# A change to a kernel

A Trainium2 kernel in raw Bass. Each change is traced through the code before it is run; then its result is given, and at the end why.

## The inputs

From the reference program:

~~~python
D_MODEL = 1024
BATCH = 1
SEQ = 256
DEPTH = 2
N_MIXERS = 2
N_LAYERS_A = (DEPTH + 1) // 2
N_LAYERS_B = DEPTH // 2
A_HEADS = 4
A_QK_DIM = D_MODEL // (2 * A_HEADS)
A_V_DIM = D_MODEL // A_HEADS
A_CHUNK = 128
A_HQ = A_HEADS * A_QK_DIM
A_HV = A_HEADS * A_V_DIM
A_IN_COLS = 2 * A_HQ + 2 * A_HV + 2 * A_HEADS
B_HEADS = 8
B_HEAD_DIM = D_MODEL // (2 * B_HEADS)
B_V_DIM = 2 * B_HEAD_DIM
B_ROT_DIM = B_HEAD_DIM // 4
ROPE_THETA = 500000.0
Q_BLOCK = 128
B_IN_COLS = 3 * D_MODEL
N_EXPERTS = 16
N_GROUPS = 4
EXPERTS_PER_GROUP = N_EXPERTS // N_GROUPS
TOP_K = 2
D_EXPERT = 512
MOE_BLOCK = 128
EPS = 1e-6
RW_HEADS = 8
RW_HEAD = 64
RW_DIM = RW_HEADS * RW_HEAD
RW_LORA_W = 64
RW_LORA_A = 64
RW_LORA_G = 128
RW_SPLITS = [RW_DIM, 2 * RW_DIM, 3 * RW_DIM, 3 * RW_DIM + RW_LORA_W,
             3 * RW_DIM + RW_LORA_W + RW_LORA_A]
SG_GROUPS = 4
SG_CHUNK = 128
SG_GROUP_DIM = 128
SG_DIM = SG_GROUPS * SG_GROUP_DIM
AB_IN_DIM = AB_SHIFT_DIM + 2 * SG_DIM
MLA_HEADS = 16
def setup_inputs(seed=0):
    out = dict(first_inputs(seed))
    for name, value in second_inputs(seed + 1).items():
        if name != "x":
            out[name + "_2"] = value
    return out
def setup_inputs(seed=0):
    import zlib
    import numpy as np
    out = dict(_drawn_inputs(seed))
    spreads = {}
    factors = {'a_h_norm': 3.146,
     'b_q_norm': 5.425,
     'b_k_norm': 7.773,
     'b_lam_k1': 2.699,
     'b_lam_k2': 3.351,
     'b_o_norm': 3.678,
     'rw_w2_2': 8.0,
     'rw_a0_2': 2.877,
     'rw_k_k_2': 8.0,
     'rw_k_a_2': 4.887,
     'rw_gn_g_2': 8.0,
     'rw_gn_b_2': 7.707,
     'sg_ln_g_2': 8.0,
     'sg_ln_b_2': 8.0,
     'sg_b_2': 2.749,
     'mla_q_norm_2': 8.0,
     'mla_kv_norm_2': 8.0,
     'moe_b_group_2': 8.0,
     'moe_b_expert_2': 8.0}
    for name, (base, spread) in spreads.items():
        noise = np.random.default_rng([zlib.crc32(name.encode()), seed]).standard_normal(out[name].shape)
        drawn = base * np.exp(spread * noise) if base else spread * noise
        out[name] = jnp.asarray(drawn.astype(out[name].dtype))
    for name, factor in factors.items():
        out[name] = (out[name] * factor).astype(out[name].dtype)
    return out
~~~

## The kernel

This version passes the check below. Parts that the changes do not touch are left out, as marked.

~~~python
from contextlib import ExitStack, contextmanager
import math
import numpy as np
import concourse.bass as bass
from concourse import mybir
F32 = mybir.dt.float32
I32 = mybir.dt.int32
ALU = mybir.AluOpType
ACT = mybir.ActivationFunctionType
AX_X = mybir.AxisListType.X
P = 128
D = 1024
KT = D // P
S = 256
# ... lines 15 to 76 left out
    names, at, parts = {}, 0, []
# ... lines 78 to 108 left out
def stage(nc, tag, names):
    names = names.split()
    with ExitStack() as held:
        sems = [held.enter_context(nc.semaphore(f"{tag}_{n}", num=STAGE_SEM0 + i)) for i, n in enumerate(names)]
# ... lines 113 to 115 left out
def linker(eng, sem):
    count = [0]
    def link(ins):
        count[0] += 1
        ins.then_inc(sem, 1)
        eng.wait_ge(sem, count[0])
    return link
def marker(eng, sem):
# ... lines 124 to 128 left out
    def need(mark_no):
        eng.wait_ge(sem, mark_no)
# ... lines 131 to 133 left out
class Chip:
# ... lines 135 to 140 left out
        self.H = sb("H", [P, KT, S])
        self.big = sb("scratch", [P, NBUF * BUF])
        self.B = [self.big[:, i * BUF:(i + 1) * BUF] for i in range(NBUF)]
        self.PS = ctx.enter_context(nc.psum_tensor("PS", [P, 8, BANK], F32))
        self.vec = sb("vec", [P, NVEC])
        self.mod = sb("mod", [P, 96])
# ... lines 147 to 151 left out
        self.ada_ones = sb("ada_ones", [P, 63])
        self.ident = sb("ident", [P, P])
        self.ones = sb("ones", [P, P])
# ... lines 155 to 159 left out
        self.plan = []
        self.used = 0
    def v(self, name, j=0, w=1):
        at, _ = VCOL[name]
        return self.vec[:, at + j:at + j + w]
    def const(self, name):
        at, w = self.cnames[name]
        return self.consts[:, at:at + w]
    def row(self, name, j=0, w=None):
        at, ww = RCOL[name]
        w = ww if w is None else w
        return self.t["rows"][0:1, at + j:at + j + w].to_broadcast([P, w])
    def unit(self, u):
        _, a, b = self.plan[u].shape
        return self.ring[:, u % RING, 0:a * b].rearrange("p (a b) -> p a b", b=b)
    def loaded(self, eng, u):
        eng.wait_ge(self.slot_loaded[u % RING], 16 * (u // RING + 1))
    def freed(self, u):
        return self.slot_free[u % RING]
    def load(self, sp, v):
        if v >= len(self.plan):
            return
        if v >= RING:
            sp.wait_ge(self.slot_free[v % RING], v // RING)
        sp.dma_start(self.unit(v), self.plan[v]).then_inc(self.slot_loaded[v % RING], 16)
    def refill(self, sp, u0, n):
        for u in range(u0, u0 + n):
            self.load(sp, u + RING)
def w_units(w, widths=None):
    k, n = w.shape
    v = w.rearrange("(k p) n -> p k n", p=P)
    out, at = [], 0
    widths = widths or [min(SLOT // (k // P), n)] * (n // min(SLOT // (k // P), n))
    for b in widths:
        out.append(v[:, :, at:at + b])
        at += b
# ... lines 196 to 202 stand in the diff
    for i, (u, _, _, _) in enumerate(tiles):
        if u is not None:
            last_of[u] = i
    with stage(nc, tag, "chain summed evicted late_evicted aside reply landed") as (
            block, chain, summed, evicted, late_evicted, aside, reply, landed):
        @block.sync
        def _(sp):
            for dst, src in loads:
                sp.dma_start(dst, src).then_inc(landed, 16)
            C.refill(sp, u0, units)
            if loads:
                sp.wait_ge(landed, 16 * len(loads))
        def gone(eng, i):
            if i in late:
                eng.wait_ge(late_evicted, sum(j in late for j in range(i + 1)))
            else:
                eng.wait_ge(evicted, sum(j not in late for j in range(i + 1)))
        @block.tensor
        def _(pe):
            seen = -1
            for i, (u, pairs, M, N) in enumerate(tiles):
                if i in tensor_at:
                    tensor_at[i](pe, aside, reply)
# ... lines 226 to 228 left out
                if i >= nb:
                    gone(pe, i - nb)
                if late.get(i) is not None:
                    gone(pe, late[i]) if late[i] >= 0 else pe.wait_ge(aside, -late[i])
                for k, (lhsT, rhs) in enumerate(pairs):
# ... lines 234 to 241 stand in the diff
                    continue
                eng.wait_ge(summed, i + 1)
# ... lines 244 to 249 stand in the diff
                evictions(act)
        else:
            @block.vector
            def _(dve):
                evictions(dve)
        if late or vector:
            @block.vector
            def _(dve):
                link = linker(dve, chain)
                if vector:
                    vector(dve, link, evicted, aside, reply, landed)
                for i in sorted(late):
                    dve.wait_ge(summed, i + 1)
                    late_evict(link, i, C.PS[0:tiles[i][2], i % nb, 0:tiles[i][3]]).then_inc(late_evicted, 1)
                if vector_end:
                    vector_end(dve, link, evicted)
    C.used += units
def cm_tiles(C, u, x, cols=None, m=P, kt=KT, at=0):
    w = C.unit(C.used + u)
    cols = cols or w.shape[2] - at
    return [(u, [(w[:, k, at + j * m:at + (j + 1) * m], x[:, k, :]) for k in range(kt)], m, S)
            for j in range(cols // m)]
def tm_tiles(C, u, x, kt=KT, cols=slice(None)):
    w = C.unit(C.used + u)
    return [(u, [(x[:, k, tt * P:(tt + 1) * P], w[:, k, cols]) for k in range(kt)], P, w[:, 0, cols].free_size())
            for tt in range(TT)]
def norm(C, tag, src, groups, per, mat, n, eps, sq, out, post=None, affine=None, center=None, floor=None,
# ... lines 277 to 286 left out
    with stage(nc, tag, "chain made mean_sum centered squared square_sum logged root scaled landed") as (
# ... lines 288 to 290 left out
        if loads:
            @block.sync
            def _(sp):
                for dst, s in loads:
                    sp.dma_start(dst, s).then_inc(landed, 16)
                sp.wait_ge(landed, 16 * len(loads))
        @block.vector
        def _(dve):
# ... lines 299 to 315 left out
            for b in range(banks):
                dve.wait_ge(root, b + 1)
# ... lines 318 to 325 left out
                for k in range(per):
                    nc.vector.scalar_tensor_tensor(affine[0][:, k, :], x[:, k, :], affine[1][:, k:k + 1], out[:, 0, :],
                                                   ALU.mult, ALU.mult).then_inc(scaled, 1)
        @block.scalar
        def _(act):
            for b in range(banks):
                for i in range(steps):
# ... lines 333 to 337 left out
                    nc.scalar.activation(sq[:, j:j + step, :], x[:, j:j + step, :], ACT.Square).then_inc(squared, 1)
            warm(C, ACT.Sqrt if by_root else ACT.Ln)
            for b in range(banks):
                o, total = out[:, b * gb:b * gb + gb, :], sums[:, b * gb:b * gb + gb, :]
                act.wait_ge(square_sum, b + 1)
# ... lines 343 to 345 left out
            if not by_root:
                for b in range(banks):
                    o = out[:, b * gb:b * gb + gb, :]
                    act.wait_ge(logged, b + 1)
                    nc.scalar.activation(o, o, ACT.Exp, scale=-0.5).then_inc(root, 1)
            if affine is not None:
                dst, _, bias = affine
                for k in range(per):
                    act.wait_ge(scaled, k + 1)
                    nc.scalar.activation(dst[:, k, :], dst[:, k, :], ACT.Identity, bias=bias[:, k:k + 1])
        @block.tensor
        def _(pe):
# ... lines 358 to 366 left out
            for b in range(banks):
                for g in range(b * gb, b * gb + gb):
                    for j in range(per):
                        tile = g * per + j
                        if tile % step == 0:
                            pe.wait_ge(squared, tile // step + 1)
                        last = nc.tensor.matmul(sums[:, g, :], mat, sq[:, tile, :],
                                                start=(j == 0), stop=(j == per - 1))
                last.then_inc(square_sum, 1)
def modulated_norm(C, tag, gain, shift, scale, loads=(), before=None):
# ... lines 377 to 384 left out
def layer_norm(C, tag, src, g, b, loads=(), before=None):
    norm(C, tag, src, 1, KT, C.ones[:, :], D, LN_EPS_COL, C.B[1], C.B[3][:, 0:S].unsqueeze(1),
         affine=(C.X[:, :, :], g, b), center=C.B[2], loads=loads, before=before)
ADA_BANK = 7
def ada_start(C):
    nc = C.nc
    with stage(nc, "ada_start", "silu cleared") as (block, silu, cleared):
        @block.scalar
        def _(act):
            nc.scalar.activation(C.small[:, 8:16], C.v("c", 0, 8), ACT.Silu).then_inc(silu, 1)
        @block.vector
        def _(dve):
            nc.vector.memset(C.ada_ones[:, :], 0.0).then_inc(cleared, 1)
            nc.vector.memset(C.ada_win[:, :, :], 0.0).then_inc(cleared, 1)
            dve.wait_ge(silu, 1)
            dve.wait_ge(cleared, 2)
            nc.vector.memset(C.ada_ones[:, 31:32], 1.0)
            nc.vector.tensor_copy(C.ada_win[:, :, 31:32], C.small[:, 8:16].unsqueeze(2))
def ada_unit(C, pe, at, u, last_u=23):
    C.loaded(pe, at)
    w = C.unit(at)
    for k in range(2):
        for g in range(4):
            last = C.nc.tensor.matmul(C.PS[32 * g:32 * g + 32, ADA_BANK, :], C.ada_win[:, 2 * g + k, 31 - u:63 - u],
                                      w[:, 2 * g + k, :], start=(k == 0 and (u == 0 or u == 12 and g > 0)), stop=(u == last_u and k == 1))
    last.then_inc(C.freed(at), 1)
def ada_fold(C, dve, link, at, acc):
    C.loaded(dve, at)
    w = C.unit(at)
    for k in range(KT):
        c = C.small[:, 8 + k:9 + k]
        last = C.nc.vector.tensor_scalar(acc, w[:, k, :], c, None, ALU.mult) if k == 0 else \
            C.nc.vector.scalar_tensor_tensor(acc, w[:, k, :], c, acc, ALU.mult, ALU.add)
# ... lines 418 to 423 stand in the diff
    rows = C.B[8][:, 512:1024]
    with stage(nc, tag, "chain summed taken turned") as (block, chain, summed, taken, turned):
        if units:
            @block.sync
            def _(sp):
                C.refill(sp, u0, units)
        @block.scalar
        def _(act):
            act.wait_ge(summed, 1)
            nc.scalar.copy(rows, C.PS[:, ADA_BANK, :]).then_inc(taken, 1)
        @block.tensor
        def _(pe):
            for u in range(units):
                ada_unit(C, pe, u0 + u, first + u, first + units - 1)
            nc.tensor.transpose(C.PS[:, 0, 0:P], C.ident[:, :], C.ident[:, :]).then_inc(summed, 1)
            pe.wait_ge(taken, 1)
            for j in range(4):
                last = nc.tensor.transpose(C.PS[:, 1, j * P:(j + 1) * P], rows[:, j * P:(j + 1) * P], C.ident[:, :])
            last.then_inc(turned, 1)
        @block.vector
        def _(dve):
            link = linker(dve, chain)
            dve.wait_ge(turned, 1)
            got = C.PS[:, 1, :].rearrange("p (j g u) -> p u j g", g=4, u=32)[:, first:first + n]
            m = C.mod[:, 4 * first:4 * (first + n)]
            link(nc.vector.tensor_reduce(m.rearrange("p (u j) -> p u j", j=4), got, AX_X, ALU.add))
            nc.vector.tensor_tensor(m, m, C.v("b_ada", 4 * first, 4 * n), ALU.add)
    C.used += units
def add_residual(C, gate):
    def evict(dve, i, ps):
        return C.nc.vector.scalar_tensor_tensor(C.X[:, i, :], ps, gate[:, i:i + 1], C.X[:, i, :], ALU.mult, ALU.add)
    return evict
def add_alpha(C, dst):
    def evict(dve, i, ps):
        return C.nc.vector.scalar_tensor_tensor(dst[:, i, :], C.X[:, i, :], ALPHA, ps, ALU.mult, ALU.add)
    return evict
def attention(C, tag, items, scale, causal, maps, scores, values, combine, buf, mask):
# ... lines 461 to 464 left out
    E = [buf[:, i * W:(i + 1) * W].rearrange("p (m k) -> p m k", m=maps) for i in range(4)]
    at = 4 * W
# ... lines 467 to 471 left out
    first = ((0, 1, 6, 7), (0, 6))[maps - 1]
    ahead = len(first)
    bank = lambda i, w0, w1: C.PS[:, first[i % ahead]:first[i % ahead] + maps, w0:w1]
    with stage(nc, tag, "chain scored limit expd probs transposed probs_T pv_done out") as (
# ... lines 476 to 546 left out
        def _(act):
            warm(C, ACT.Exp)
            for i in range(n + 4):
# ... lines 550 to 564 left out
                if i < n:
# ... lines 566 to 568 left out
                    for m in range(maps):
                        last = nc.scalar.activation(E[i % 4][:, m, 0:nks[i] * P], C.PS[:, first[i % ahead] + m, 0:nks[i] * P],
# ... lines 571 to 575 left out
def mlstm_loads(C):
    t, misc = C.t, C.B[4]
    return [(misc[:, 0:64].rearrange("p (k n) -> p k n", n=8),
             t["a_w_in"].rearrange("(k p) n -> p k n", p=P)[:, :, 3072:3080]),
            (misc[0:4, 64:64 + 512].rearrange("p (h m) -> p h m", h=4),
# ... lines 581 to 586 stand in the diff
    V = C.B[1].rearrange("p (t v) -> p t v", t=TT)
    O = tiles3(C.B[2])
    NUM = tiles3(C.B[3])
# ... lines 590 to 597 left out
    at = [i for i, x in enumerate(ML_UNITS) if x == "w"]
    tiles = cm_tiles(C, at[0], C.H) + cm_tiles(C, at[1], C.H) + tm_tiles(C, at[2], C.H) + tm_tiles(C, at[3], C.H) \
        + cm_tiles(C, at[4], C.H) + cm_tiles(C, at[5], C.H) \
        + [(None, [(wg[:, k, 4 * g:4 * g + 4], C.H[:, k, :]) for k in range(KT)], 4, S) for g in range(2)]
    def evict(act, i, ps):
# ... lines 603 to 612 left out
    fold_at = [C.used + i for i, x in enumerate(ML_UNITS) if x == "a"]
    FOLD = [C.B[7][:, i * 512:(i + 1) * 512] for i in range(2)]
    def fold(dve, link, evicted, aside, reply, landed):
        for n, at in enumerate(fold_at):
            if n >= 2:
                dve.wait_ge(reply, n - 1)
# ... lines 619 to 634 stand in the diff
            link = linker(dve, chain)
            link(nc.vector.memset(ones4, 1.0))
            link(nc.vector.scalar_tensor_tensor(tmp, gf, -1.0, gf, ALU.mult, ALU.max))
            dve.sem_inc(abs_z, 1)
# ... lines 639 to 642 left out
            dve.sem_inc(u_ready, 1)
# ... lines 644 to 648 left out
            dve.sem_inc(u_ready, 1)
        @block.scalar
        def _(act):
            act.wait_ge(abs_z, 1)
            nc.scalar.activation(tmp, tmp, ACT.Exp, scale=-1.0).then_inc(log1p, 1)
            act.wait_ge(log1p, 1)
# ... lines 655 to 667 stand in the diff
            last.then_inc(u_T, 1)
    Dm = [tiles3(C.B[6], 2 * i, 2) for i in range(2)]
    Wm = [tiles3(C.B[6], 4 + 2 * i, 2) for i in range(2)]
    r = C.B[7][:, 0:S]
# ... lines 672 to 680 stand in the diff
                if h >= 2:
                    pe.wait_ge(taken, h - 1)
                nc.tensor.matmul(C.PS[:, h % 2, 0:S], sel[:, h, :], negm, start=True, stop=True)
# ... lines 684 to 686 left out
                                            Q[:, h, :], start=True, stop=True)
                last.then_inc(scored, 1)
            start(0)
# ... lines 690 to 697 stand in the diff
                w = Wm[h % 2]
                for st in range(TT):
                    nc.tensor.matmul(C.PS[:, 4, 0:S], C.ones[:, :], w[:, st, :], start=(st == 0), stop=(st == 1))
# ... lines 701 to 706 left out
        def _(dve):
            link = linker(dve, chain)
# ... lines 709 to 715 left out
            for h in range(4):
# ... lines 717 to 731 left out
                link(nc.vector.tensor_tensor(NUM[:, 2 * h:2 * h + 2, :], C.PS[:, 5:7, 0:S],
                                             r.unsqueeze(1).to_broadcast([P, 2, S]), ALU.mult))
                dve.sem_inc(taken, 1)
        @block.scalar
        def _(act):
# ... lines 737 to 744 stand in the diff
            last = nc.vector.scalar_tensor_tensor(NUM[:, j, :], NUM[:, j, :], C.v("a_h_norm", j), R4[:, j // 2, :],
                                                  ALU.mult, ALU.mult)
# ... lines 747 to 754 stand in the diff
            (m[:, 1536:1792].bitcast(I32), C.t["positions"].to_broadcast([P, S])), (m[:, 1792:2048], C.row("lam"))]
def diff_attention(C):
    nc = C.nc
# ... lines 758 to 760 left out
    m = C.B[9]
    rot, mask, inv = m[:, 0:P], m[:, P:2 * P], m[:, 256:257]
    cos, sin, ang, k = (m[:, 512 + i * S:512 + (i + 1) * S] for i in range(4))
# ... lines 764 to 770 stand in the diff
        if i < 16:
            return nc.scalar.copy(K_[:, i - 8, :], ps)
        a, tt = divmod(i - 16, 2)
# ... lines 774 to 778 left out
    def tables(dve, link, aside):
# ... lines 780 to 792 left out
        dve.sem_inc(aside, 1)
        dve.wait_ge(aside, 2)
        nc.vector.tensor_scalar(lam[:, 4:5], lam[:, 2:3], lam[:, 3:4], LAM_INIT, ALU.subtract, ALU.add)
        nc.vector.tensor_scalar(C.small[:, 24:25], C.v("b_o_norm"), 1.0 - LAM_INIT, None, ALU.mult)
    def sines(act, aside):
        act.wait_ge(aside, 1)
        nc.scalar.activation(sin, ang, ACT.Sin)
        nc.scalar.activation(cos, k, ACT.Sin)
        nc.scalar.activation(lam[:, 2:4], lam[:, 0:2], ACT.Exp).then_inc(aside, 1)
    R8 = tiles3(C.B[6])
    chunks = []
    for n, (X, gain) in enumerate(((Q, C.v("b_q_norm")), (K_, C.v("b_k_norm")))):
        SQ, RT = tiles3(C.B[4 + n]), tiles3(C.B[6 + n])
        chunks += [(X[:, j:j + 2, :], gain, SQ[:, j:j + 2, :], RT[:, j:j + 2, :]) for j in range(0, KT, 2)]
# ... lines 807 to 815 stand in the diff
            act.wait_ge(square_sum, c + 1)
            nc.scalar.activation(chunks[c][3], two(4 + c % 2), ACT.Ln, bias=C.small[:, EPS_COL:EPS_COL + 1],
                                 scale=1.0 / 64).then_inc(logged, 1)
        def inverse_roots(act, cs):
            for c in cs:
                act.wait_ge(logged, c + 1)
                nc.scalar.activation(chunks[c][3], chunks[c][3], ACT.Exp, scale=-0.5).then_inc(root, 1)
        def scalar_part(i):
            def f(act, aside, evicted):
                if i == 2:
                    sines(act, aside)
                if i % 2 == 0 and i <= 16:
                    act.wait_ge(evicted, i)
                    square(i // 2 - 1)
                if i % 2 and 3 <= i:
                    log(act, (i - 3) // 2)
                if i == 10:
                    inverse_roots(act, range(4))
                if i == 17:
                    inverse_roots(act, range(4, 8))
# ... lines 836 to 841 stand in the diff
                    if c >= 2:
                        pe.wait_ge(logged, c - 1)
                    nc.tensor.matmul(two(4 + c % 2), C.ones64[:, :], chunks[c][2], start=True, stop=True).then_inc(square_sum, 1)
                for c in {12: (0,), 13: (1,), 14: (2,), 15: (3,), 18: (4, 5), 19: (6, 7)}.get(i, ()):
                    pe.wait_ge(normed, c + 1)
                    if c >= 2:
                        pe.wait_ge(roped, c - 1)
                    nc.tensor.matmul(two(6 + c % 2), rot, chunks[c][0], start=True, stop=True).then_inc(turned, 1)
# ... lines 850 to 856 stand in the diff
                    nc.vector.scalar_tensor_tensor(x, x, gain, r, ALU.mult, ALU.mult).then_inc(normed, 1)
                    dve.wait_ge(normed, c + 1)
                    nc.vector.tensor_tensor(r, x, wide(cos), ALU.mult).then_inc(scaled, 1)
                for c in cs:
                    x, _, tmp, r = chunks[c]
                    dve.wait_ge(turned, c + 1)
# ... lines 863 to 869 stand in the diff
              lambda h, kb: [(V[:, kb, h * P:(h + 1) * P], P, 0)],
              (lambda h, qb: O[:, h:h + 1, qb * P:(qb + 1) * P], lam[:, 4:5]), C.big[:, 5 * BUF:7 * BUF], mask)
    def post(link, b):
        o = O[:, 2 * b:2 * b + 2, :]
        nc.vector.scalar_tensor_tensor(o, o, C.small[:, 24:25], R8[:, 2 * b:2 * b + 2, :], ALU.mult, ALU.mult)
    norm(C, "da_on", O, 8, 1, C.ones[:, :], P, EPS_COL, C.B[4], R8, post)
    project(C, "da_out", cm_tiles(C, 0, O) + cm_tiles(C, 1, O), 2, add_residual(C, C.mod[:, 64:72]), on="dve")
# ... lines 877 to 880 left out
def mla(C):
# ... lines 882 to 885 left out
    CQ, CKV = tiles3(C.B[5], 0, 2), tiles3(C.B[5], 2, 2)
# ... lines 887 to 892 left out
    tiles = cm_tiles(C, 0, C.X) + cm_tiles(C, 1, C.X, m=96)
    def evict(act, i, ps):
# ... lines 895 to 902 left out
    both = tiles3(C.B[5], 0, 4)
# ... lines 904 to 907 left out
    tiles = cm_tiles(C, 0, CQ, m=96, kt=2)
# ... lines 909 to 923 left out
    def evict(act, i, ps):
# ... lines 925 to 933 left out
    order = sorted(late)
# ... lines 935 to 961 left out
def cross_attention(C, tag, src, gain, bias):
# ... lines 963 to 967 left out
    tiles = cm_tiles(C, 0, M) + cm_tiles(C, 1, M) + tm_tiles(C, 2, M) + tm_tiles(C, 3, M)
    first_q = len(tiles)
    tiles += cm_tiles(C, 4, C.X) + cm_tiles(C, 5, C.X)
    def evict(act, i, ps):
# ... lines 972 to 979 left out
    with ExitStack() as held:
        mean_sum, centered, squared, square_sum, logged, root, scaled, normed = (
# ... lines 982 to 987 left out
        def pe_squares(pe, aside, reply):
            for j in range(KT):
                if j % 2 == 0:
                    pe.wait_ge(squared, j // 2 + 1)
                last = nc.tensor.matmul(squares, C.ones[:, :], sq[:, j, :], start=(j == 0), stop=(j == KT - 1))
            last.then_inc(square_sum, 1)
        def dve_norm(dve, link, evicted, aside, reply, landed):
# ... lines 995 to 999 left out
            dve.wait_ge(root, 1)
            for j in range(KT):
                nc.vector.scalar_tensor_tensor(C.X[:, j, :], cen[:, j, :], gain[:, j:j + 1], r,
                                               ALU.mult, ALU.mult).then_inc(scaled, 1)
        def act_squares(act, aside, evicted):
            for j in range(0, KT, 2):
                act.wait_ge(centered, j // 2 + 1)
                nc.scalar.activation(sq[:, j:j + 2, :], cen[:, j:j + 2, :], ACT.Square).then_inc(squared, 1)
        def act_root(act, aside, evicted):
            act.wait_ge(square_sum, 1)
            nc.scalar.activation(r, squares, ACT.Ln, bias=C.small[:, LN_EPS_COL:LN_EPS_COL + 1], scale=1.0 / D).then_inc(logged, 1)
            act.wait_ge(logged, 1)
            nc.scalar.activation(r, r, ACT.Exp, scale=-0.5).then_inc(root, 1)
        def act_bias(act, aside, evicted):
            for j in range(KT):
                act.wait_ge(scaled, j + 1)
                nc.scalar.activation(C.X[:, j, :], C.X[:, j, :], ACT.Identity, bias=bias[:, j:j + 1]).then_inc(normed, 1)
        def pe_wait(pe, aside, reply):
            pe.wait_ge(normed, KT)
# ... lines 1019 to 1069 left out
def route(C, tag, M, X, hier):
    nc = C.nc
    E, G = M.E, 4
# ... lines 1073 to 1080 left out
        at = o[0]
# ... lines 1082 to 1091 left out
    with stage(nc, tag, "chain logits sig chosen ranks ex") as (block, chain, logits, sig, chosen, ranks, ex):
# ... lines 1093 to 1127 left out
        def _(dve):
# ... lines 1129 to 1159 left out
            if hier:
                link(nc.vector.tensor_reduce(s2, mk, AX_X, ALU.max))
                link(nc.vector.tensor_tensor(ghot_in[:, 8:10], s2, s1, ALU.subtract))
                dve.sem_inc(ex, 1)
            pick_first(nc, link, mk, iota1, h2, tmp, mx, sh)
            link(nc.vector.tensor_tensor(sel, h1, h2, ALU.add))
            dve.sem_inc(chosen, 1)
# ... lines 1167 to 1195 left out
    live, before, key, hit, one = (o1(i) for i in range(5))
# ... lines 1197 to 1230 left out
        last = nc.tensor.transpose(C.PS[0:w, 3, tt * P:(tt + 1) * P], M.pick_w[:, tt, 0:w], C.ident[:, :])
# ... lines 1232 to 1237 left out
def row_product(C, x, ws, bank, col=slice(None), ks=None):
# ... lines 1239 to 1253 left out
        last = nc.tensor.transpose(C.PS[:, bank, f * P:f * P + w], M.act[0:w, f * P:(f + 1) * P], C.ident[0:w, 0:w])
# ... lines 1255 to 1259 left out
        last = nc.tensor.matmul(C.PS[:, bank, j * S:(j + 1) * S], M.yg[0:w, d * P:(d + 1) * P], gT[0:w, :],
                                start=True, stop=True)
    return last
def accumulate(C, M, q, bank, done):
    nc = C.nc
    y = M.yacc[:, 2 * q:2 * q + 2, :].rearrange("p j t -> p (j t)")
    nc.vector.tensor_tensor(y, y, C.PS[:, bank, :], ALU.add).then_inc(done, 1)
def experts(C, tag, M, sources, halves):
# ... lines 1268 to 1272 left out
    with stage(nc, tag, names) as (block, picked, gathered, taken, first_done, gate_done, up_done, silu_done, act_ready, act_turned,
                                   actT_ready, down_done, y_taken, scattered, added, gT_moved, chain):
        @block.sync
        def _(sp):
            with sp.Fori(0, pairs - 1) as i:
                for j in range(6):
                    v = u0 + RING + j
                    src = sources[j // 2](2 * i + (2 + j % 2))
                    sp.wait_ge(C.slot_free[v % RING], i + v // RING)
                    sp.dma_start(C.unit(v), src).then_inc(C.slot_loaded[v % RING], 16)
            C.refill(sp, u0 + 6 * (pairs - 1), 6)
        @block.tensor
        def _(pe):
# ... lines 1286 to 1297 left out
            with pe.Fori(0, pairs) as p:
                pe.wait_ge(taken, p + 1)
                arrived(p, 0)
                first, second = [C.unit(u0), C.unit(u0 + 1)], [C.unit(u0 + 2), C.unit(u0 + 3)]
                if halves:
                    gate, up = slice(0, 512), slice(512, 1024)
                    row_product(C, M.xg, first, 2, gate, range(0, 4))
                    row_product(C, M.xg, first, 3, up, range(0, 4)).then_inc(first_done, 1)
# ... lines 1306 to 1308 left out
                else:
                    row_product(C, M.xg, first, 2).then_inc(gate_done, 1)
# ... lines 1311 to 1370 left out
def experts_left(C, tag, M, loads, gate, up):
    nc = C.nc
    names = "gate_in up_in down_in picked gathered taken gate_done silu_done act_ready act_turned actT_ready down_done y_taken scattered added"
    with stage(nc, tag, names) as (block, gate_in, up_in, down_in, picked, gathered, taken, gate_done, silu_done, act_ready, act_turned,
# ... lines 1375 to 1383 left out
        def _(sp):
            def body(n):
                e = entry(sp, 1, n, M.E - 1)
                parts = [(dst, src(e)) for dst, src in loads]
                sp.wait_ge(down_done, n + 1)
                for (dst, src), loaded in zip(parts, (gate_in, up_in, down_in)):
                    sp.dma_start(dst, src).then_inc(loaded, 16)
            blocks(sp, body)
        @block.tensor
        def _(pe):
            pe.sem_inc(down_done, 1)
# ... lines 1395 to 1415 left out
        def _(act):
            def body(n):
                act.wait_ge(gathered, n + 1)
                take_gathered(C, M, 64, taken)
                act.wait_ge(gate_done, n + 1)
                nc.scalar.activation(M.sil[0:64, :], C.PS[0:64, 2, :], ACT.Silu).then_inc(silu_done, 1)
                act.wait_ge(act_turned, n + 1)
                nc.scalar.copy(M.actT[:, :, 0:64],
                               C.PS[:, 4, :].rearrange("p (f c) -> p f c", c=P)[:, :, 0:64]).then_inc(actT_ready, 1)
                act.wait_ge(down_done, n + 2)
                nc.scalar.copy(M.yg[0:64, :], C.PS[0:64, 5:7, :].rearrange("p b n -> p (b n)")).then_inc(y_taken, 1)
            blocks(act, body)
        @block.vector
        def _(dve):
            dve.sem_inc(added, 1)
            def body(n):
                e, first = entry(dve, 1, n, M.E - 1), entry(dve, 9, n, S - 64)
# ... lines 1433 to 1459 left out
    both = M.ow_gu.rearrange("p (k n) -> p k n", k=KT)
# ... lines 1461 to 1489 left out
def mixer_ab(C, close):
    nc = C.nc
    B = C.B
    half = lambda b, i: tiles3(b, 4 * i, 4)
    PR = C.big[:, 0:14 * S].rearrange("p (j t) -> p j t", t=S)
# ... lines 1495 to 1506 left out
    tiles = cm_tiles(C, 0, C.X) + tm_tiles(C, 1, C.X) + cm_tiles(C, 2, C.X)
# ... lines 1508 to 1513 left out
    def evict(act, i, ps):
# ... lines 1515 to 1528 left out
    def gate_norm(dve, link, evicted, aside, reply, landed):
        for k in range(KT):
            close(k).then_inc(reply, 1)
# ... lines 1532 to 1539 left out
        nc.vector.tensor_scalar(var, var, 1.0 / P, LN_EPS, ALU.mult, ALU.add).then_inc(aside, 1)
        dve.wait_ge(aside, 2)
        link(nc.vector.reciprocal(var, var))
        link(nc.vector.tensor_tensor(z, z, full(var), ALU.mult))
        both = lambda x: x.unsqueeze(1).to_broadcast([P, TT, 512])
        link(nc.vector.tensor_tensor(Z, Z, both(lng), ALU.mult))
        nc.vector.tensor_tensor(Z, Z, both(lnb), ALU.add).then_inc(aside, 1)
        dve.wait_ge(evicted, 8)
        shift(dve, link, 12, 2, DF[0]).then_inc(aside, 1)
    def whole(pe, aside, reply):
        pe.wait_ge(reply, KT)
    def gate_root(act, aside, evicted):
        act.wait_ge(aside, 1)
        nc.scalar.activation(var, var, ACT.Sqrt).then_inc(aside, 1)
    def low_rank(act, aside, evicted):
        act.wait_ge(aside, 4)
        nc.scalar.activation(PR[0:64, 12, :], PR[0:64, 12, :], ACT.Tanh)
        nc.scalar.activation(PR[:, 13, :], PR[:, 13, :], ACT.Sigmoid)
    def mixed(link, i, ps):
        g, tt = divmod(i - first_mix, 2)
        c = slice(tt * P, (tt + 1) * P)
        link(nc.vector.tensor_tensor(q3[:, i - first_mix, :], ps, bs[:, g, :], ALU.add))
        return nc.vector.tensor_tensor(MIX[:, 4 + g, c], q3[:, i - first_mix, :], U[:, g, c], ALU.mult)
# ... lines 1563 to 1566 left out
    project(C, "ab_in", tiles, 6, evict, loads=mixer_ab_loads(C), late=late, late_evict=mixed, vector=gate_norm,
            vector_end=shifts, scalar_at={9: gate_root, first_mix + 8: low_rank}, tensor_at={0: whole})
# ... lines 1569 to 1572 left out
    tiles = [(None, [(w2[0:64, j * P:(j + 1) * P], PR[0:64, 12, :])], P, S) for j in range(4)] \
        + [(None, [(w2[64:128, j * P:(j + 1) * P], PR[64:128, 12, :])], P, S) for j in range(4)] \
        + [(None, [(g2[:, j * P:(j + 1) * P], PR[:, 13, :])], P, S) for j in range(4)]
    def evict(act, i, ps):
# ... lines 1577 to 1612 left out
    with stage(nc, "rw_scale", "chain expd bonus made turned") as (block, chain, expd, bonus, made, turned):
        @block.tensor
        def _(pe):
            for j in range(4):
                last = nc.tensor.matmul(C.PS[:, j // 2, (j % 2) * S:(j % 2 + 1) * S], C.ones64[:, :], E[:, j, :],
                                        start=True, stop=True)
            last.then_inc(bonus, 1)
            for n, src in enumerate((v, Bt, Kt)):
                if n:
                    pe.wait_ge(made, n)
                for tt in range(TT):
                    for j in range(4):
                        last = nc.tensor.transpose(C.PS[:, 2 + 2 * n + tt, j * P:(j + 1) * P],
                                                   src[:, j, tt * P:(tt + 1) * P], C.ident[:, :])
                last.then_inc(turned, 1)
        @block.scalar
        def _(act):
            nc.scalar.activation(Bt, CS, ACT.Exp, scale=-1.0).then_inc(expd, 1)
            nc.scalar.activation(Rt, CS, ACT.Exp).then_inc(expd, 1)
            nc.scalar.activation(At, LW, ACT.Exp).then_inc(expd, 1)
            act.wait_ge(expd, 3)
            for n, dst in enumerate((Vtok, Btok, Ktok)):
                act.wait_ge(turned, n + 1)
                nc.scalar.copy(dst, C.PS[:, 2 + 2 * n:4 + 2 * n, :])
        @block.vector
        def _(dve):
            link = linker(dve, chain)
            dve.wait_ge(expd, 1)
            link(nc.vector.tensor_tensor(Kt, K2, Bt, ALU.mult))
            nc.vector.tensor_tensor(Bt, BV, Bt, ALU.mult).then_inc(made, 2)
            dve.wait_ge(bonus, 1)
            nc.vector.tensor_tensor(BON, C.PS[:, 0:2, :].rearrange("p b (h t) -> p (b h) t", t=S), v, ALU.mult)
            dve.wait_ge(expd, 3)
            link(nc.vector.tensor_copy(PC, flat(Rt).rearrange("p (j c u) -> p j c u", j=4, u=RC)[:, :, :, RC - 1]))
            nc.vector.tensor_tensor(Rt, r, Rt, ALU.mult)
            nc.vector.scalar_tensor_tensor(At, At, -1.0, KK, ALU.mult, ALU.mult)
# ... lines 1649 to 1662 left out
    for tb in range(TT):
# ... lines 1664 to 1674 left out
        with stage(nc, f"rw_mat{tb}", "chain product masked turned") as (block, chain, product, masked, turned):
            @block.tensor
            def _(pe):
# ... lines 1678 to 1686 left out
                last.then_inc(turned, 1)
# ... lines 1688 to 1690 left out
                last.then_inc(turned, 1)
            @block.vector
            def _(dve):
# ... lines 1694 to 1697 left out
                dve.sem_inc(masked, 1)
                dve.wait_ge(product, 2)
                link(nc.vector.tensor_tensor(UM, bank8(2), m_d, ALU.mult))
                dve.sem_inc(masked, 1)
                dve.wait_ge(product, 3)
                link(nc.vector.tensor_tensor(NT, bank8(4), m_ltT, ALU.mult))
                dve.sem_inc(masked, 1)
# ... lines 1705 to 1709 left out
            def _(act):
                act.wait_ge(turned, 1)
                for hh in range(2):
                    nc.scalar.copy(X0[:, 4 * hh:4 * hh + 4, 0:64],
                                   C.PS[:, 2, :].rearrange("p (j c) -> p j c", c=P)[:, :, 64 * hh:64 * hh + 64])
                act.wait_ge(turned, 2)
                nc.scalar.copy(X0[:, :, 64:128], C.PS[:, 4, :].rearrange("p (i c) -> p i c", c=64))
        with stage(nc, f"rw_inv{tb}", "chain squared grown taken taken_T applied solved gturned") as (
                block, chain, squared, grown, taken, taken_T, applied, solved, gturned):
            @block.tensor
            def _(pe):
                for n in range(3):
# ... lines 1722 to 1726 left out
                    last.then_inc(squared, 1)
# ... lines 1728 to 1743 left out
            def _(act):
                for n in range(3):
                    act.wait_ge(squared, n + 1)
                    if n:
                        act.wait_ge(applied, n)
                    nc.scalar.copy(UM, bank8(0)).then_inc(taken, 1)
                for n, (dst, b) in enumerate(((Y, 0), (Zs, 2))):
                    act.wait_ge(applied, 4 + n)
                    nc.scalar.copy(dst[:, 0:4, :], bank8(b)[:, 0:4, :]).then_inc(solved, 1)
                act.wait_ge(gturned, 1)
                nc.scalar.copy(GT[:, :, tc], C.PS[:, 6, :].rearrange("p (j c) -> p j c", c=P))
            @block.vector
            def _(dve):
                link = linker(dve, chain)
                for n in range(3):
                    if n < 2:
                        dve.wait_ge(squared, n + 1)
# ... lines 1761 to 1765 left out
                    dve.sem_inc(grown, 1)
# ... lines 1767 to 1776 left out
                dve.sem_inc(solved, 1)
# ... lines 1778 to 1783 left out
    with stage(nc, "rw_seq", "chain state read sa update shown intra") as (block, chain, state, read, sa, update, shown, intra):
# ... lines 1785 to 1814 left out
        def _(dve):
            link = linker(dve, chain)
            link(nc.vector.memset(ST, 0.0))
            dve.sem_inc(state, 1)
            for c in range(S // RC):
# ... lines 1820 to 1823 left out
                dve.sem_inc(sa, 1)
# ... lines 1825 to 1831 left out
                dve.sem_inc(state, 1)
# ... lines 1833 to 1848 left out
    T = tiles3(B[0])
    project(C, "ab_out", cm_tiles(C, 0, MIX) + cm_tiles(C, 1, MIX), 2, add_alpha(C, T), on="dve",
            loads=cross_attention_loads(C))
# ... lines 1852 to 1865 stand in the diff
    for l in range(2):
        if l == 0:
            w = w_units(t["ab_w_in_2"], [512, 512, 512, 256, 512, 512])
            plan += w[4:6] + w[3:4] + w[0:3] + w_units(t["ab_w_out_2"])
        else:
            w = t["mla_w_in_2"]
            plan += w_units(w[:, 0:512]) + [w.rearrange("(k p) n -> p k n", p=P)[:, :, 448:544]]
            plan += w_units(t["mla_wq_b_2"]) + w_units(t["mla_wkv_b_2"]) + w_units(t["mla_w_out_2"])
        plan += w_units(t["xa_wkv_2"][l]) + w_units(t["xa_wq_2"][l]) + w_units(t["xa_wo_2"][l])
        v = moe2_rows(t, l)
        for e in range(0, 32, 2):
            plan += [w for x in v for w in (x[e], x[e + 1])]
    return plan
def two_blocks(nc, t, cnames, out):
    with ExitStack() as ctx:
        C = Chip(nc, t, ctx, cnames)
        C.plan = weight_plan(t)
        with stage(nc, "start", "landed") as (block, landed):
            @block.sync
            def _(sp):
                small = [(C.vec[:, :], t["vec"]), (C.ident[:, :], C.const("ident")), (C.ones[:, :], C.const("ones")),
                         (C.ones64[:, :], C.const("ones64")), (C.X[:, :, :], t["x_T"])] + mlstm_loads(C)
                for dst, src in small:
                    sp.dma_start(dst, src).then_inc(landed, 16)
                for v in range(RING):
                    C.load(sp, v)
                sp.wait_ge(landed, 16 * len(small))
            @block.vector
            def _(dve):
                for col, value in ((EPS_COL, EPS), (LN_EPS_COL, LN_EPS), (GN_EPS_COL, GN_EPS), (ONE_COL, 1.0)):
                    nc.vector.memset(C.small[:, col:col + 1], value)
# ... lines 1897 to 1899 left out
        for l in range(2):
            mod = C.mod[:, 48 * l:48 * l + 48]
# ... lines 1902 to 1914 left out
        with stage(nc, "end", "stored") as (block, stored):
            @block.sync
            def _(sp):
                sp.dma_start(out, C.X[:, :, :]).then_inc(stored, 16)
                sp.wait_ge(stored, 16)
# ... lines 1920 to 1971 left out
~~~

## The check

Each version is built for the chip and then run in the instruction-level simulator with its race detector on. The run must end, and the outputs must be finite and agree with the reference within bounds. A version can fail by a data race, a semaphore race, a deadlock, NaN or inf, wrong values, a read of memory that it has not written, or a refusal by the build. The simulator fills memory that was never written with NaN and refuses most reads of bytes that still belong to an earlier tile.

## Change 1, to the kernel above

~~~diff
--- before.py
+++ after.py
@@ -196,7 +196,7 @@
     assert at == n
     return out
 def project(C, tag, tiles, units, evict, on="act", nb=4, loads=(), late={}, late_evict=None,
-            vector=None, vector_end=None, scalar_at={}, tensor_at={}):
+            vector=None, vector_end=None, scalar_at={}, tensor_at={}, tensor_end=None, vector_at={}):
     nc = C.nc
     u0 = C.used
     last_of = {}
@@ -234,8 +234,13 @@
                     last = nc.tensor.matmul(C.PS[0:M, i % nb, 0:N], lhsT, rhs,
                                             start=(k == 0), stop=(k == len(pairs) - 1))
                 last.then_inc(summed, 1)
+            if tensor_end:
+                tensor_end(pe, aside, reply)
         def evictions(eng):
+            link = linker(eng, chain)
             for i, (u, _, M, N) in enumerate(tiles):
+                if i in vector_at:
+                    vector_at[i](eng, link, aside, reply)
                 if i in scalar_at:
                     scalar_at[i](eng, aside, evicted)
                 if i in late:
@@ -244,6 +249,8 @@
                 if u is not None and last_of[u] == i:
                     eng.sem_inc(C.freed(u0 + u), 1)
                 evict(eng, i, C.PS[0:M, i % nb, 0:N]).then_inc(evicted, 1)
+            if len(tiles) in vector_at:
+                vector_at[len(tiles)](eng, link, aside, reply)
         if on == "act":
             @block.scalar
             def _(act):
@@ -418,6 +425,14 @@
         if k < KT - 1:
             link(last)
     return last
+def ada_columns(C, pe, fold, bank, at):
+    for j in range(4):
+        last = C.nc.tensor.matmul(C.PS[:, bank, at + j:at + j + 1], fold[:, j * P:(j + 1) * P], C.ones[:, 0:1],
+                                  start=True, stop=True)
+    return last
+def ada_bias(C, dve, first, n, bank, at):
+    m = C.mod[:, 4 * first:4 * (first + n)]
+    return C.nc.vector.tensor_tensor(m, C.PS[:, bank, at:at + 4 * n], C.v("b_ada", 4 * first, 4 * n), ALU.add)
 def ada_finish(C, tag, units=0, first=0, n=24):
     nc = C.nc
     u0 = C.used
@@ -581,6 +596,8 @@
              C.const("sel")[0:4, :].rearrange("p (h m) -> p h m", h=4)),
             (misc[:, 576:704], C.const("key_le"))]
 ML_UNITS = "wawawaawaawawa"
+ML_OUT_UNITS = "wawaaa"
+DA_UNITS = "wawaawaawaawaw"
 def mlstm(C):
     nc = C.nc
     Q, K_ = tiles3(C.B[0], 0, 4), tiles3(C.B[0], 4, 4)
@@ -619,16 +636,15 @@
             link(ada_fold(C, dve, link, at, FOLD[n % 2]))
             dve.sem_inc(C.freed(at), 1)
             dve.sem_inc(aside, 1)
+        dve.wait_ge(reply, 8)
+        ada_bias(C, dve, 4, 8, ADA_BANK, 0)
     def add_up(n):
         def f(pe, aside, reply):
-            u = 4 + n
             pe.wait_ge(aside, n + 1)
-            nc.tensor.matmul(C.PS[0:32, ADA_BANK, :], C.ada_ones[:, 31 - u:63 - u], FOLD[n % 2],
-                             start=(n == 0), stop=False).then_inc(reply, 1)
+            ada_columns(C, pe, FOLD[n % 2], ADA_BANK, 4 * n).then_inc(reply, 1)
         return f
     project(C, "ml_in", tiles, len(ML_UNITS), evict, vector=fold,
             tensor_at={i: add_up(n) for n, i in enumerate((3, 5, 7, 9, 10, 11, 15, 18))})
-    a0 = C.used
     with stage(nc, "ml_gate", "chain abs_z log1p u_ready u_T") as (block, chain, abs_z, log1p, u_ready, u_T):
         @block.vector
         def _(dve):
@@ -655,13 +671,8 @@
             nc.scalar.activation(tmp, tmp, ACT.Ln, bias=1.0).then_inc(log1p, 1)
             act.wait_ge(u_ready, 2)
             nc.scalar.activation(emt, emt, ACT.Exp)
-        @block.sync
-        def _(sp):
-            C.refill(sp, a0, 2)
         @block.tensor
         def _(pe):
-            for x in range(2):
-                ada_unit(C, pe, a0 + x, 12 + x)
             pe.wait_ge(u_ready, 1)
             for tt in range(TT):
                 last = nc.tensor.transpose(C.PS[:, 0, 4 * tt:4 * tt + 4], u[:, tt * P:(tt + 1) * P], C.ident[0:4, 0:4])
@@ -672,9 +683,6 @@
     dn = C.B[7][:, S:2 * S]
     with stage(nc, "ml_mix", "chain bcast clamped expd scored weighted summed taken") as (
             block, chain, bcast, clamped, expd, scored, weighted, summed, taken):
-        @block.sync
-        def _(sp):
-            C.refill(sp, a0 + 2, 10)
         @block.tensor
         def _(pe):
             def start(h):
@@ -690,8 +698,6 @@
             for h in range(4):
                 if h < 3:
                     start(h + 1)
-                for x in range(2 + 5 * h // 2, 2 + 5 * (h + 1) // 2):
-                    ada_unit(C, pe, a0 + x, 12 + x)
                 pe.wait_ge(weighted, h + 1)
                 if h:
                     pe.wait_ge(taken, h)
@@ -737,8 +743,6 @@
             for h in range(4):
                 act.wait_ge(clamped, h + 1)
                 nc.scalar.activation(Dm[h % 2], Dm[h % 2], ACT.Exp).then_inc(expd, 1)
-    C.used += 12
-    ada_finish(C, "ada_rest", first=4, n=20)
     R4 = tiles3(C.B[5], 0, 4)
     def post(link, b):
         for j in range(4 * b, 4 * b + 4):
@@ -747,8 +751,27 @@
         link(last)
         nc.vector.tensor_tensor(NUM[:, 4 * b:4 * b + 4, :], NUM[:, 4 * b:4 * b + 4, :], O[:, 4 * b:4 * b + 4, :], ALU.mult)
     norm(C, "ml_norm", NUM, 4, 2, C.ones[:, :], 256, EPS_COL, C.B[4], R4, post)
-    tiles = cm_tiles(C, 0, NUM) + cm_tiles(C, 1, NUM)
-    project(C, "ml_out", tiles, 2, add_residual(C, C.mod[:, 16:24]), on="dve")
+    at = [i for i, x in enumerate(ML_OUT_UNITS) if x == "w"]
+    tiles = cm_tiles(C, at[0], NUM) + cm_tiles(C, at[1], NUM)
+    fold_out = [C.used + i for i, x in enumerate(ML_OUT_UNITS) if x == "a"]
+    HELD = [C.B[0][:, i * 512:(i + 1) * 512] for i in range(4)]
+    def fold_one(n):
+        def f(dve, link, aside, reply):
+            link(ada_fold(C, dve, link, fold_out[n], HELD[n]))
+            dve.sem_inc(C.freed(fold_out[n]), 1)
+            dve.sem_inc(aside, 1)
+        return f
+    def biased(dve, link, aside, reply):
+        dve.wait_ge(reply, 4)
+        ada_bias(C, dve, 12, 4, ADA_BANK, 0)
+    def sum_one(n):
+        def f(pe, aside, reply):
+            pe.wait_ge(aside, n + 1)
+            ada_columns(C, pe, HELD[n], ADA_BANK, 4 * n).then_inc(reply, 1)
+        return f
+    project(C, "ml_out", tiles, len(ML_OUT_UNITS), add_residual(C, C.mod[:, 16:24]), on="dve",
+            vector_at={0: fold_one(0), 1: fold_one(1), 3: fold_one(2), 5: fold_one(3), 8: biased},
+            tensor_at={4: sum_one(0), 5: sum_one(1), 7: sum_one(2)}, tensor_end=sum_one(3))
 def diff_attention_loads(C):
     m = C.B[9]
     return [(m[:, 0:P], C.const("rot_b")), (m[:, P:2 * P], C.const("causal_add")), (m[:, 256:258], C.const("inv_b")),
@@ -764,7 +787,10 @@
     posi = m[:, 1536:1792].bitcast(I32)
     lamr = m[:, 1792:2048]
     lam = C.small[:, 16:24]
-    tiles = sum([cm_tiles(C, u, C.H) for u in range(4)], []) + tm_tiles(C, 4, C.H) + tm_tiles(C, 5, C.H)
+    at = [i for i, x in enumerate(DA_UNITS) if x == "w"]
+    tiles = sum([cm_tiles(C, u, C.H) for u in at[0:4]], []) + tm_tiles(C, at[4], C.H) + tm_tiles(C, at[5], C.H)
+    fold_at = [C.used + i for i, x in enumerate(DA_UNITS) if x == "a"]
+    HELD = [C.B[8][:, i * 512:(i + 1) * 512] for i in range(4)]
     def evict(act, i, ps):
         if i < 8:
             return nc.scalar.copy(Q[:, i, :], ps)
@@ -807,9 +833,15 @@
     two = lambda b: C.PS[:, b, :].rearrange("p (h t) -> p h t", t=S)
     wide = lambda x: x.unsqueeze(1).to_broadcast([P, 2, S])
     with ExitStack() as held:
-        squared, square_sum, logged, root, normed, scaled, turned, roped = (
+        squared, square_sum, logged, root, normed, scaled, turned, roped, folded, added_up = (
             held.enter_context(nc.semaphore(f"da_{n}")) for n in (
-                "squared", "square_sum", "logged", "root", "normed", "scaled", "turned", "roped"))
+                "squared", "square_sum", "logged", "root", "normed", "scaled", "turned", "roped", "folded", "added_up"))
+        def fold(dve, link, n):
+            if n >= 4:
+                dve.wait_ge(added_up, n - 3)
+            link(ada_fold(C, dve, link, fold_at[n], HELD[n % 4]))
+            dve.sem_inc(C.freed(fold_at[n]), 1)
+            dve.sem_inc(folded, 1)
         def square(c):
             nc.scalar.activation(chunks[c][2], chunks[c][0], ACT.Square).then_inc(squared, 1)
         def log(act, c):
@@ -836,6 +868,9 @@
             return f
         def tensor_part(i):
             def f(pe, aside, reply):
+                for n in {4: (0,), 5: (1,), 7: (2,), 9: (3,), 10: (4,), 11: (5,), 17: (6,), 18: (7,)}.get(i, ()):
+                    pe.wait_ge(folded, n + 1)
+                    ada_columns(C, pe, HELD[n % 4], 3, 4 * n).then_inc(added_up, 1)
                 if i % 2 and 3 <= i <= 17:
                     c = (i - 3) // 2
                     pe.wait_ge(squared, c + 1)
@@ -850,7 +885,14 @@
             return f
         def vector_part(dve, link, evicted, aside, reply, landed):
             tables(dve, link, aside)
+            for n in range(6):
+                fold(dve, link, n)
             for cs in (range(4), range(4, 8)):
+                if cs[0]:
+                    for n in range(6, 8):
+                        fold(dve, link, n)
+                    dve.wait_ge(added_up, 8)
+                    ada_bias(C, dve, 16, 8, 3, 0)
                 for c in cs:
                     x, gain, _, r = chunks[c]
                     dve.wait_ge(root, c + 1)
@@ -863,7 +905,7 @@
                     link(nc.vector.tensor_tensor(tmp, two(6 + c % 2), wide(sin), ALU.mult))
                     dve.wait_ge(scaled, c + 1)
                     nc.vector.tensor_tensor(x, r, tmp, ALU.add).then_inc(roped, 1)
-        project(C, "da_in", tiles, 6, evict, vector=vector_part, scalar_at={i: scalar_part(i) for i in range(2, 18)},
+        project(C, "da_in", tiles, len(DA_UNITS), evict, nb=3, vector=vector_part, scalar_at={i: scalar_part(i) for i in range(2, 18)},
                 tensor_at={i: tensor_part(i) for i in range(3, 20)})
     attention(C, "da_att", [(h, qb) for h in range(8) for qb in range(TT)], 64 ** -0.5, True, 2,
               lambda h, mm, qb, nk: [(Q[64 * mm:64 * mm + 64, h, qb * P:(qb + 1) * P], K_[64 * mm:64 * mm + 64, h, 0:nk * P])],
@@ -1852,14 +1894,16 @@
     return T
 def weight_plan(t):
     plan = []
-    ada0 = w_units(t["w_ada"][0])
+    def mixed(order, w, a):
+        return [next(w if x == "w" else a) for x in order]
+    ada0, ada1 = w_units(t["w_ada"][0]), iter(w_units(t["w_ada"][1]))
     plan += ada0[:4]
     for l in range(2):
         if l == 0:
-            w_in, rest = iter(w_units(t["a_w_in"][:, 0:3072])), iter(ada0[4:])
-            plan += [next(w_in if x == "w" else rest) for x in ML_UNITS] + w_units(t["w_ada"][1]) + w_units(t["a_w_out"])
+            plan += mixed(ML_UNITS, iter(w_units(t["a_w_in"][:, 0:3072])), iter(ada0[4:]))
+            plan += mixed(ML_OUT_UNITS, iter(w_units(t["a_w_out"])), ada1)
         else:
-            plan += w_units(t["b_w_in"]) + w_units(t["b_w_out"])
+            plan += mixed(DA_UNITS, iter(w_units(t["b_w_in"])), ada1) + w_units(t["b_w_out"])
         gu, dn = moe1_rows(t, l)
         for e in range(0, 16, 2):
             plan += [w for x in (gu[:, :, 0:4, :], gu[:, :, 4:8, :], dn) for w in (x[e], x[e + 1])]
~~~

### Trace

1. Hunks in order.
- `project` gains `tensor_end` and `vector_at`. `evictions` builds a `linker(eng, chain)`, calls `vector_at[i]` before tile i, and calls `vector_at[len(tiles)]` after the loop.
- `ada_columns` issues four matmuls of one column each into `PS[:, bank, at+j]`. `ada_bias` adds `b_ada` into `C.mod`.
- New orders `ML_OUT_UNITS` and `DA_UNITS`.
- `ml_in`: `add_up` now uses `ada_columns` in bank 7, and the fold ends with `reply` 8 and `ada_bias(4, 8)`.
- `ml_gate` and `ml_mix` lose their refills and `ada_unit` calls. `C.used += 12` and `ada_rest` go.
- `ml_out`: 6 units, four folds in `B[0]`, bank 7, `aside`, `reply`.
- `da_in`: 14 units, eight folds in `B[8]`, bank 3, `nb=3`, new semaphores `folded` and `added_up`.
- `weight_plan` interleaves the ada units.

2. Is the arithmetic the same? With `fold` as stationary operand and `C.ones[:, 0:1]` moving, output column `at+j` on partition m is the sum over k of `fold[k, 128j+m]`. The removed route transposed `rows` and reduced over g to put unit u, block j, at mod column 4u+j. The new column is `4*n + j`, and `ada_bias` writes `4*first` onward. The layouts agree. Shapes are [128,128] by [128,1] in fp32 into PSUM, and `ada_bias` has one PSUM input, which VectorE may read.

3. Do the `start=True` matmuls damage each other? Each clears the written bits of the whole bank. The Trainium skill's PSUM page says that bits go and data stays, and a lost bit matters only for a later accumulation. Every column here is one matmul with start and stop, so nothing accumulates across. In bank 7 the earlier group of `ada_unit` has been read out in the first ada stage, and no later accumulation resumes it.

4. Coverage of `C.mod`. Units 4 to 11 give columns 16:48 in `ml_in`. `ml_out` gives `ada_bias(12, 4)`, columns 48:64. `da_in` gives `ada_bias(16, 8)`, columns 64:96. Readers: `add_residual(C.mod[:, 16:24])` in `ml_out` comes after `ml_in`, and 64:72 in `da_out` comes after `da_in`. Layer 1's `mod` starts at 48. The call lines are left out, but shift and scale for its first norm need 16 columns, 48:64, ready before it. None is left unwritten.

5. Plan against consumption. `w_ada` has 12 units per layer. `ML_UNITS` holds 6 w and 8 a, taking `ada0[4:]`. `ML_OUT_UNITS` "wawaaa" holds 2 w and 4 a. `DA_UNITS` has w at 0,2,5,8,11,13 and a at 1,3,4,6,7,9,10,12, so 6 and 8. ada1 is used up: 4+8=12. `project` adds 14, 6 and 14 to `C.used`. The layer 0 experts start at 4+14+6=24 instead of 32. `experts` reuses `v % RING` for every pair of 6 units, which implies a ring of 6. Its start slot goes from 2 to 0. Layer 1 experts start at 24+48+16=88, as before (32+48+8), which is slot 4. The addressing takes u mod RING, so alignment is free. Each fold frees its unit once, each w unit is freed once by `last_of`.

6. Waits belonging to the removed blocks. `ml_gate` PE now begins at `wait_ge(u_ready, 1)` and `ml_mix` with `start(0)`. Neither waited on ada results. The refills had gone with ada units that are no longer in that place of the plan. No printed wait is orphaned.

7. `ml_in` end: `add_up` points stay 3,5,7,9,10,11,15,18, all below 22 tiles. Fold 2 waits `reply` 1, fold 7 waits `reply` 6, then DVE waits `reply` 8. The increment rides on the last of four matmuls, and matmuls complete in program order, so FOLD reuse is covered.

8. `ml_out` by hand. DVE: fold0, evict 0, fold1, evict 1, 2, fold2, evict 3, 4, fold3, evict 5 to 7, wait `reply` 4. PE: tiles 0 to 3; before 4 waits `aside` 1; before 5 waits 2 (needs evict 0); before 7 waits 3 (needs `summed` 3); at the end waits 4 (needs tile 4 summed). Every wait points backwards. Units 18 to 23 were requested by the refill of `ml_in`. `HELD` has four separate slices of `B[0]`, 4*512=2048 columns. Q and K_ there are dead: the tiles read `NUM` in `B[3]`. Only one linker increments `chain`, since `vector` is unset. Fold results reach PE after `link` has waited for the last product, so no VectorE overlap is relied on.

9. `da_in` ring. Indices 0 to 5 are present. Load 6 needs w0 freed (tile 3), 7 needs fold0, 8 needs w2 (tile 7), 9 needs fold1, 10 needs fold2, 11 needs w5 (tile 11), 12 needs fold3, 13 needs fold4. Does PE at 11 stall? It waits `folded` 6, fold5 reads index 9, behind load 8, which needs eviction of tile 7. Tile 7 precedes, and ScalarE there needs only `square_sum` from PE at 7. Fold4 needs `added_up` 1, issued at 4, and fold5 needs 2, issued at 5. No cycle.

10. Later half. PE at 12 waits `normed` 1, which needs `root` 1 from ScalarE at 10, after tile 9. DVE's first half finishes with `turned` 4 from PE at 15. Then fold6 (index 10) and fold7 (index 12, after load 11, after tile 11). PE at 17 waits `folded` 7, then supplies square 7. At 18 it waits `folded` 8 and issues `added_up` 8 before waiting `normed` 5. DVE's wait for 8 is thus met first. `root` 5 needs ScalarE at 17, which needs tile 16 and `square_sum` 8. PE supplied both. PE at 19 waits `roped` 5 and 6, which follow `turned` 5 and 6 from 18.

11. `nb=3` against bank 3. Tiles use banks 0 to 2, squares 4 and 5, rotation 6 and 7, columns 3. `gone(pe, i - nb)` follows nb. PE at tile i needs eviction i-3, and what ScalarE at i-1 needs from PE is already issued. DVE reads bank 3 only after `added_up` 8, and PE does not write it again, so no collision. HELD slot n%4 is rewritten after `added_up` n-3, the reader of fold n-4.

12. What is unseen: whether `B[8]` is free in `da_in` (the Q, K_, V, O lines are left out; printed users are B[4] to B[7] and B[9]), and whether `C.small[:, 8:16]` survives layer 0's experts until the DA folds. Printed writers of `small` there touch 16:25 and the constant columns. Two more held semaphores are a small growth, with no printed limit reached.

13. Weighing: no printed line yields a fault. The riskiest new access is the late fold chain in `da_in`, closed by the tensor part issuing `added_up` 8 ahead of its `normed` wait and by `dve.wait_ge(added_up, n - 3)`. The forecast is a pass, with remaining doubt on the unseen buffers.

Verdict before the run: it passes the check (chance of passing: 84 in 100).

### Result

The version passed the check. It also gave the right result on a Trainium2 chip.

## Why change 1 passed

A near version failed with a data race:

~~~text
PsumBankConflict: PSUM bank conflict (core 0): PE WRITE(PS) and the earlier Activation READ(PS) both use PSUM bank 3, partitions 0-31, and nothing orders them: the earlier instruction is Activation instruction #164 and engine PE is only synchronized with Activation instructions through #161.
Prior Instruction I-2844 : ACT TensorCopy out=[dt.float32@scratch_set+768:[[20480, 128], [1, 256]]] in=[dt.float32@PS_set+1536:[[4096, 128], [1, 256]]]  update:S[da_in_evicted]++1
[cut]
~~~

From that version to this one:

~~~diff
--- before.py
+++ after.py
@@ -792,5 +792,4 @@
     fold_at = [C.used + i for i, x in enumerate(DA_UNITS) if x == "a"]
     HELD = [C.B[8][:, i * 512:(i + 1) * 512] for i in range(4)]
-    ADA_AT = 256
     def evict(act, i, ps):
         if i < 8:
@@ -835,7 +834,7 @@
     wide = lambda x: x.unsqueeze(1).to_broadcast([P, 2, S])
     with ExitStack() as held:
-        squared, square_sum, logged, root, normed, scaled, turned, roped, folded, added_up, biased = (
+        squared, square_sum, logged, root, normed, scaled, turned, roped, folded, added_up = (
             held.enter_context(nc.semaphore(f"da_{n}")) for n in (
-                "squared", "square_sum", "logged", "root", "normed", "scaled", "turned", "roped", "folded", "added_up", "biased"))
+                "squared", "square_sum", "logged", "root", "normed", "scaled", "turned", "roped", "folded", "added_up"))
         def fold(dve, link, n):
             if n >= 4:
@@ -872,7 +871,5 @@
                 for n in {4: (0,), 5: (1,), 7: (2,), 9: (3,), 10: (4,), 11: (5,), 17: (6,), 18: (7,)}.get(i, ()):
                     pe.wait_ge(folded, n + 1)
-                    ada_columns(C, pe, HELD[n % 4], 3, ADA_AT + 4 * n).then_inc(added_up, 1)
-                if i == 19:
-                    pe.wait_ge(biased, 1)
+                    ada_columns(C, pe, HELD[n % 4], 3, 4 * n).then_inc(added_up, 1)
                 if i % 2 and 3 <= i <= 17:
                     c = (i - 3) // 2
@@ -896,5 +893,5 @@
                         fold(dve, link, n)
                     dve.wait_ge(added_up, 8)
-                    ada_bias(C, dve, 16, 8, 3, ADA_AT).then_inc(biased, 1)
+                    ada_bias(C, dve, 16, 8, 3, 0)
                 for c in cs:
                     x, gain, _, r = chunks[c]
@@ -909,5 +906,5 @@
                     dve.wait_ge(scaled, c + 1)
                     nc.vector.tensor_tensor(x, r, tmp, ALU.add).then_inc(roped, 1)
-        project(C, "da_in", tiles, len(DA_UNITS), evict, vector=vector_part, scalar_at={i: scalar_part(i) for i in range(2, 18)},
+        project(C, "da_in", tiles, len(DA_UNITS), evict, nb=3, vector=vector_part, scalar_at={i: scalar_part(i) for i in range(2, 18)},
                 tensor_at={i: tensor_part(i) for i in range(3, 20)})
     attention(C, "da_att", [(h, qb) for h in range(8) for qb in range(TT)], 64 ** -0.5, True, 2,
~~~

The easiest break is `da_in`, where `ada_columns(C, pe, HELD[n % 4], 3, 4 * n)` writes PSUM bank 3 between projection tiles. Tiles write and are evicted from `C.PS[0:M, i % nb, 0:N]`. With `nb=3` they stay in banks 0 to 2. Squares use 4 and 5, rotations 6 and 7, so bank 3 has only PE's columns and VectorE's `ada_bias`, which follows `dve.wait_ge(added_up, 8)`.

The near version left `nb` at 4, so tile 3 was in bank 3. Its columns began at `ADA_AT = 256`, past the 256 columns of tiles 3, 7, 11 and 15, which separates bytes but not banks. PE runs the hook of tile 4 before its own `gone` wait. Its latest wait on ScalarE was for `squared` 1, issued before the evictions of tiles 2 and 3; `folded` 1 comes from VectorE and does not cover them. The message fits: Activation #164 reads `PS_set+1536`, the start of bank 3, and writes `scratch_set+768`, likely Q tile 3. PE was synchronized through #161, likely `square(0)`. `biased` guarded only the other end, tile 19.

The deciding rule, in the message and the Trainium skill's PSUM page, is that two engines must be ordered per bank and quadrant, disjoint columns included. The near version on a chip: not run. By that page the overlap would raise `PSUM_COLLISION`.

The trace in hindsight. The forecast was right. Step 11 decided it: "Tiles use banks 0 to 2, squares 4 and 5, rotation 6 and 7, columns 3". Recounted, this holds. The ring order in step 9 and the waits in steps 7, 8 and 10 also recount correctly. Step 13 ranked the fold chain as riskiest, while the near run broke at the bank that step 11 had closed. Step 12 left open `B[8]` and `C.small[:, 8:16]`, and step 4 left open the 48:64 readers; all rest on left-out lines. The passes in the simulator and on the chip leave no sign of a fault in any of them.

To carry over. When matmuls for a side job are slipped between rotating projection tiles, list the bank of every tile from `i % nb` and check that the side job's bank is outside that rotation, or that the side job is ordered after each eviction and its own read before the next tile in that bank. Disjoint columns in one bank are not enough.
